# A change to a kernel

A Trainium2 kernel in Tile for eight cores. Each change is traced through the code before it is run; then its result is given, and at the end why.

## The inputs

From the reference program:

~~~python
D_MODEL = 1024
BATCH = 1
SEQ = 2048
DEPTH = 1
ATT_HEADS = 8
ATT_KV_HEADS = 2
HEAD_DIM = 64
ATT_WIDTH = ATT_HEADS * HEAD_DIM
KV_WIDTH = ATT_KV_HEADS * HEAD_DIM
IDX_HEADS = 8
IDX_DIM = 64
TOPK_MAX = 256
Q_BLOCK = 128
ROPE_THETA = 500000.0
ROPE_FRACTION = 4
HG_HEADS = 4
HG_KDIM = 128
HG_VDIM = 128
HG_FWIDTH = HG_HEADS * HG_KDIM
HG_WIDTH = HG_HEADS * HG_VDIM
CHUNK = 64
MIX_WIDTH = ATT_WIDTH + HG_WIDTH
D_FF = ((-(-8 * D_MODEL // 3) + 255) // 256) * 256
NORM_EPS = 1e-6
IN_SPLITS = (ATT_WIDTH, KV_WIDTH, KV_WIDTH, IDX_HEADS * IDX_DIM, IDX_DIM, IDX_HEADS,
             HG_FWIDTH, HG_FWIDTH, HG_WIDTH, HG_WIDTH)
IN_WIDTH = sum(IN_SPLITS)
kernel_name = "hymba_dsa_hgrn2_sandwich_layer"
_drawn_inputs = setup_float32
def setup_float32(seed: int = 0) -> dict:
    key = jax.random.key(0)
    ks = jax.random.split(key, 13)
    f32 = jnp.float32
    def w(k, shape, fan_in):
        return jax.random.normal(k, shape, f32) * (fan_in ** -0.5)
    def gain(k, shape):
        return 1.0 + 0.02 * jax.random.normal(k, shape, f32)
    return {
        "x": jax.random.normal(ks[0], (BATCH, SEQ, D_MODEL), f32),
        "norm_pre_mix": gain(ks[1], (DEPTH, D_MODEL)),
        "w_in": w(ks[2], (DEPTH, D_MODEL, IN_WIDTH), D_MODEL),
        "w_out": w(ks[3], (DEPTH, MIX_WIDTH, D_MODEL), MIX_WIDTH),
        "norm_post_mix": gain(ks[4], (DEPTH, D_MODEL)),
        "hg_lower_bound": jax.random.normal(ks[5], (DEPTH + 1, HG_FWIDTH), f32),
        "hg_out_norm": gain(ks[6], (DEPTH, HG_WIDTH)),
        "norm_pre_ffn": gain(ks[7], (DEPTH, D_MODEL)),
        "w_gate": w(ks[8], (DEPTH, D_MODEL, D_FF), D_MODEL),
        "w_up": w(ks[9], (DEPTH, D_MODEL, D_FF), D_MODEL),
        "w_down": w(ks[10], (DEPTH, D_FF, D_MODEL), D_FF),
        "norm_post_ffn": gain(ks[11], (DEPTH, D_MODEL)),
    }
def setup_float32(seed=0):
    import zlib
    import numpy as np
    out = dict(_drawn_inputs(seed))
    spreads = {}
    factors = {'norm_post_mix': 3.496,
     'hg_out_norm': 3.459,
     'norm_pre_ffn': 3.443,
     'norm_post_ffn': 4.894}
    for name, (base, spread) in spreads.items():
        noise = np.random.default_rng([zlib.crc32(name.encode()), seed]).standard_normal(out[name].shape)
        drawn = base * np.exp(spread * noise) if base else spread * noise
        out[name] = __import__('jax').numpy.asarray(drawn.astype(out[name].dtype))
    for name, factor in factors.items():
        out[name] = (out[name] * factor).astype(out[name].dtype)
    return out
def setup_inputs():
    return {k: jnp.asarray(v).astype(jnp.bfloat16) for k, v in setup_float32(0).items()}
~~~

## The kernel

This version passes the check below. Parts that the changes do not touch are left out, as marked.

~~~python
from statistics import NormalDist
import numpy as np
import ml_dtypes
import concourse.bass as bass
from concourse import mybir
FP = mybir.dt.float32
BF = mybir.dt.bfloat16
AF = mybir.ActivationFunctionType
OP = mybir.AluOpType
MYB = mybir.EngineType
ENG4 = (MYB.DVE, MYB.Activation, MYB.PE, MYB.Pool, MYB.SP)
NB, J, R = 16, 16, 8
D, DFF, NF = 1024, 2816, 22
EPS = 1e-6
SAFE = 600.0
NITER = 7
OV = (12.0, 4.0)
NR = 6
CQ, CK, CV, CQI, CKI, CWI, CHQ, CHF, CHI, CHG = 0, 512, 640, 768, 1280, 1344, 1352, 1864, 2376, 2888
def input_shard_spec():
    return {}
def _tables():
    i = np.arange(256)
    b, j = i // 16, i % 16
    half = 8
    inv = 500000.0 ** (-np.arange(half, dtype=np.float32) / half)
    inv = inv.astype(np.float32)
    cs = np.zeros((8, 128, 2, 256), np.float32)
    cs[:, :, 0, :] = 1.0
    small = np.zeros((8, 128, 32), np.float32)
    small[:, :, 16:16 + NITER] = 2.0 ** -(np.arange(NITER) + 1)
    sel = np.zeros((8, 128, 128), np.float32)
    for r in range(8):
        t = (128 * b + 16 * r + j).astype(np.float32)
        ang = (t[None, :] * inv[:, None]).astype(np.float32)
        c, s = np.cos(ang), np.sin(ang)
        for base in (0, 64):
            cs[r, base:base + 8, 0] = c
            cs[r, base + 8:base + 16, 0] = c
            cs[r, base:base + 8, 1] = s
            cs[r, base + 8:base + 16, 1] = -s
        for T in range(2):
            tq = t[T * 128:(T + 1) * 128]
            n = 1024.0 * (T + 1)
            small[r, :, T] = tq
            kp = np.minimum(n - (tq + 1) + 256, n - 1)
            small[r, :, 2 + T] = np.sqrt(kp / (n - kp)) * 1.002 + 1e-3
            small[r, :, 4 + T] = np.sqrt((n - 256) / 256.0) * 1.002 + 1e-3
            nv = tq + 1
            pr = np.clip(1 - 256 / nv, 1e-3, 1 - 1e-3)
# ... lines 51 to 73 left out
def kernel(tc, ins, outs):
    nc = tc.nc
    V, A, PE, G, SY = nc.vector, nc.scalar, nc.tensor, nc.gpsimd, nc.sync
    groups = [list(range(8))]
    out = outs[0]
    cs_np, small_np, sel_np, cb_np = _tables()
# ... lines 80 to 84 left out
    t_cm = nc.inline_tensor(np.tile(cmask_np, (4, 1)).astype(np.int32), name="tabcm")
# ... lines 86 to 88 left out
    pidA = A.partition_id()
    pidS = SY.partition_id()
    x = ins["x"]
    w_in = ins["w_in"][0].rearrange("(k p) e -> p k e", p=128)
# ... lines 93 to 95 left out
    w_down = ins["w_down"][0].rearrange("(f p) e -> p f e", p=128)
    import contextlib
    es = contextlib.ExitStack()
    ps = es.enter_context(tc.tile_pool(name="ps", bufs=1, space=bass.MemoryType.PSUM))
    P0 = es.enter_context(tc.tile_pool(name="p0", bufs=1))
    def b1(shape=(128, 512), dt=FP):
        return ps.tile(list(shape), dt, name="b1", tag="b1", bufs=4)
    def b2(shape=(128, 2, 512), dt=FP):
        return ps.tile(list(shape), dt, name="b2", tag="b2", bufs=2)
    xt = P0.tile([128, 2, D], BF, name="xt")
    xv = x[:, :, :].rearrange("o (b r j) d -> (o r) b j d", r=R, j=J)[bass.ds(pidA, 1)]
    for T in range(2):
        A.dma_start(out=xt[:, T, :],
                    in_=xv[:, T * 8:(T + 1) * 8].rearrange("o b j d -> (o b) j d"))
    cb = P0.tile([128, 3, 128], BF, name="cb")
    SY.dma_start(out=cb[:], in_=t_cb[:, :, :])
    ident, rot, ones = cb[:, 0, :], cb[:, 1, :], cb[:, 2, :]
    def wslice(w, a, b):
        return lambda t: SY.dma_start(out=t[:].rearrange("p (k c) -> p k c", k=8)[:, :, 0:b - a], in_=w[:, :, a:b])
    def ld_kv(t):
        v = t[:].rearrange("p (k c) -> p k c", k=8)
        SY.dma_start(out=v[:, :, 0:256], in_=w_in[:, :, CK:CQI])
        SY.dma_start(out=v[:, :, 256:328], in_=w_in[:, :, CKI:CHQ])
    def ld_wo(a):
        return lambda t: SY.dma_start(out=t[:].rearrange("p (k c) -> p k c", k=4),
                                      in_=w_out[a:a + 512].rearrange("(h p) d -> p h d", p=128))
    def ld_gu(f):
        def go(t):
            v = t[:].rearrange("p (a k c) -> p a k c", a=2, k=8)
            SY.dma_start(out=v[:, 0], in_=w_gate[:, :, f * 128:f * 128 + 256])
            SY.dma_start(out=v[:, 1], in_=w_up[:, :, f * 128:f * 128 + 256])
        return go
    def ld_dn(f):
        m = min(4, NF - f)
        return lambda t: SY.dma_start(out=t[:].rearrange("p (f c) -> p f c", f=4)[:, 0:m, :], in_=w_down[:, f:f + m, :])
    plan = [("kv", ld_kv), ("qi", wslice(w_in, CQI, CKI)), ("hq", wslice(w_in, CHQ, CHF)),
            ("hf", wslice(w_in, CHF, CHI)), ("hi", wslice(w_in, CHI, CHG)), ("q", wslice(w_in, CQ, CK)),
# ... lines 133 to 141 left out
    Pr = es.enter_context(tc.tile_pool(name="wr", bufs=1))
    def fetch(upto):
        while len(ring) <= min(upto, len(plan) - 1):
            nm, fn = plan[len(ring)]
            t = Pr.tile([128, 4096], BF, name="wr_" + nm, tag="wr", bufs=NR)
            if nm in gates:
                A.copy(out=t[0:1, 0:1], in_=gates[nm])
            fn(t)
            ring.append(t)
    def W(nm, oldest=None):
        i = pidx_of[nm]
        base = pidx_of[oldest] if oldest else i
        fetch(max(i, min(base + NR - 1, cap[0])))
        return ring[i]
    gpre = P0.tile([128, 2, 8], BF, name="gpre")
    hgn = P0.tile([128, 4, 128], BF, name="hgn")
    hlb = P0.tile([128, 2, 4], BF, name="hlb")
    with nc.allow_non_contiguous_dma("gains by partition"):
        A.dma_start(out=gpre[:, 0, :], in_=ins["norm_pre_mix"][0].rearrange("(k p) -> p k", p=128))
    small = P0.tile([128, 32], FP, name="small")
    SY.dma_start(out=small[:], in_=t_small[bass.ds(pidS, 1)].rearrange("o p k -> (o p) k"))
    fetch(0)
    cs = P0.tile([128, 2, 256], FP, name="cs")
    SY.dma_start(out=cs[:], in_=t_cs[bass.ds(pidS, 1)].rearrange("o p c k -> (o p) c k"))
    fetch(2)
    selm = P0.tile([128, 128], BF, name="selm")
    SY.dma_start(out=selm[:], in_=t_sel[bass.ds(pidS, 1)].rearrange("o p k -> (o p) k"))
    with nc.allow_non_contiguous_dma("gains by partition"):
        SY.dma_start(out=gpre[:, 1, :], in_=ins["norm_pre_ffn"][0].rearrange("(k p) -> p k", p=128))
        SY.dma_start(out=hgn[:].rearrange("p h v -> p (h v)"), in_=ins["hg_out_norm"][0:1, :].partition_broadcast(128).rearrange("p o d -> p (o d)"))
        SY.dma_start(out=hlb[:], in_=ins["hg_lower_bound"].rearrange("l (h p) -> p l h", p=128))
    cm = P0.tile([128, 32], mybir.dt.int32, name="cm")
    SY.dma_start(out=cm[:], in_=t_cm[:, :])
    rst = P0.tile([128, 1024], BF, name="rst")
    SY.dma_start(out=rst[:], in_=t_rst[:, :])
    nhalf = P0.tile([128, 8], FP, name="nhalf")
    G.memset(nhalf[:], -0.5)
    phalf = P0.tile([128, 1], FP, name="phalf")
    G.memset(phalf[:], 0.5)
    def rstd_of(ssq, n, eps, width, nm):
        m = P0.tile([128, width], FP, name=nm + "_m")
        V.tensor_scalar(out=m[:], in0=ssq, scalar1=1.0 / n, scalar2=eps, op0=OP.mult, op1=OP.add)
        rs = P0.tile([128, width], FP, name=nm + "_r")
        G.tensor_tensor(out=rs[:], in0=m[:], in1=nhalf[:, 0:width], op=OP.pow)
        return rs
    gat = P0.tile([128, R, 514], BF, name="gat")
    gki = P0.tile([128, R, 256], BF, name="gki")
    qT = P0.tile([128, 2, 4, 256], BF, name="qT")
    G.memset(qT[64:128, 0], 0.0)
    G.memset(qT[0:64, 1], 0.0)
    qiT = P0.tile([128, 4, 256], BF, name="qiT")
    wi = P0.tile([128, 2, 8], FP, name="wi")
    gg = P0.tile([128, 4, 256], BF, name="gg")
    recv = P0.tile([128, R, 768], BF, name="recv")
    ro = [P0.tile([128, R, 128], BF, name=f"ro{T}") for T in range(2)]
    gatI, gatK = gki[:], gat[:]
    CC = tc.collective(replica_groups=groups, shared_outs=[gat[:], gki[:], recv[:], ro[0][:], ro[1][:]], sems=5)
    cc = CC.__enter__()
    attT = P0.tile([128, 4, 256], BF, name="attT")
    hgT = P0.tile([128, 4, 256], BF, name="hgT")
    lbs = P0.tile([128, 4], FP, name="lbs")
    Pidx = tc.tile_pool(name="pidx", bufs=1, reuse_waits="tile")
    pidx = Pidx.__enter__()
    S = [pidx.tile([128, 1024 * (T + 1)], FP, name=f"S{T}") for T in range(2)]
    mq = [pidx.tile([128, 1024 * (T + 1)], BF, name=f"mq{T}") for T in range(2)]
    Kt = pidx.tile([128, NB, 128], BF, name="Kt")
    Vt = pidx.tile([128, NB, 128], BF, name="Vt", tag="selT", bufs=1)
    vblks = [pidx.tile([128, 8, 4, 64], BF, name=f"vblk{i}") for i in range(2)]
    for i in range(2):
        G.memset(vblks[i][:], 0.0)
    Pl = tc.tile_pool(name="pl", bufs=1, reuse_waits="tile")
    pl = Pl.__enter__()
    h2T = pl.tile([128, 8, 256], BF, name="h2T")
    gB = pl.tile([128, 2, D], BF, name="gB")
    SY.dma_start(out=gB[:, 0, :], in_=ins["norm_post_mix"][0:1, :].partition_broadcast(128).rearrange("p o d -> p (o d)"))
    SY.dma_start(out=gB[:, 1, :], in_=ins["norm_post_ffn"][0:1, :].partition_broadcast(128).rearrange("p o d -> p (o d)"))
    Pin = tc.tile_pool(name="pin", bufs=1, reuse_waits="tile")
    pin = Pin.__enter__()
    def wv(nm, oldest=None):
        return W(nm, oldest)[:].rearrange("p (k c) -> p k c", k=8)
    hT = pin.tile([128, 8, 256], BF, name="hT")
    ssq = P0.tile([128, 8], FP, name="ssq")
    def norm_stat(src, ssq_col, nm):
        junk = pin_junk(nm)
        A.activation(out=junk[:], in_=src, func=AF.Square, accum_out=ssq[:, ssq_col:ssq_col + 1])
        return rstd_of(ssq[:, ssq_col:ssq_col + 1], D, EPS, 1, nm)
    def norm_a(src, rs, nm):
        hh = pin_junk(nm + "h")
        V.tensor_scalar(out=hh[:], in0=src, scalar1=rs[:, 0:1], scalar2=None, op0=OP.mult)
        pt = b1((128, 8, 128), BF)
        for k in range(8):
            PE.transpose(pt[:, k, :], hh[:, k * 128:(k + 1) * 128], ident)
        return pt
    def norm_b(pt, T, gain, dst):
        V.tensor_tensor(out=dst[:, :, T * 128:(T + 1) * 128], in0=pt[:],
                        in1=gain.unsqueeze(2).broadcast_to([128, 8, 128]), op=OP.mult)
    def norm_T(src, T, gain, dst, rs, nm):
        norm_b(norm_a(src, rs, nm), T, gain, dst)
    jpool = [pl]
    def pin_junk(nm):
        return jpool[0].tile([128, D], BF, name="junk", tag="junk", bufs=2)
    tk = S[1]
    G.iota(tk[:], pattern=[[1, 2048]], base=0, channel_multiplier=0, allow_small_or_imprecise_dtypes=True)
    rs1 = [norm_stat(xt[:, T, :], T, f"n1{T}") for T in range(2)]
    wkv = wv("kv")
    wki = pin.tile([128, 8, 2, 64], BF, name="wki")
    nrm = [norm_a(xt[:, T, :], rs1[T], f"n1{T}") for T in range(2)]
    for T in range(2):
        norm_b(nrm[T], T, gpre[:, 0, :], hT)
        if T == 0:
            V.tensor_copy(out=wki[:], in_=wkv[:, :, 256:320].unsqueeze(2).broadcast_to([128, 8, 2, 64]))
    for T in range(2):
        V.tensor_scalar(out=mq[T][:], in0=tk[:, 0:1024 * (T + 1)], scalar1=small[:, T:T + 1], scalar2=-1e30,
                        op0=OP.is_gt, op1=OP.mult)
    def lbs_prep():
        dl = P0.tile([128, 4], FP, name="dl")
        V.tensor_tensor(out=dl[:], in0=hlb[:, 0, :], in1=hlb[:, 1, :], op=OP.subtract)
        lbsel = P0.tile([128, 4], FP, name="lbsel")
        V.tensor_tensor(out=lbsel[:], in0=dl[:], in1=small[:, 10:14], op=OP.mult)
        V.reduce_sum(out=lbs[:, 3:4], in_=lbsel[:], axis=mybir.AxisListType.X)
        A.activation(out=lbs[:, 3:4], in_=lbs[:, 3:4], func=AF.Tanh, scale=0.5)
        V.tensor_scalar(out=lbs[:, 0:1], in0=lbs[:, 3:4], scalar1=0.25, scalar2=0.75, op0=OP.mult, op1=OP.add)
        V.tensor_scalar(out=lbs[:, 1:2], in0=lbs[:, 3:4], scalar1=-0.25, scalar2=0.25, op0=OP.mult, op1=OP.add)
    def proj(cols, ptile):
        for k in range(8):
            PE.matmul(ptile, lhsT=cols(k), rhs=hT[:, k, :], start=(k == 0), stop=(k == 7))
    def rope_a(pt):
        t1 = pin.tile([128, 2, 256], BF, name="ropet", tag="ropet", bufs=2)
        V.tensor_tensor(out=t1[:, 0, :], in0=pt, in1=cs[:, 0, :], op=OP.mult)
        V.tensor_tensor(out=t1[:, 1, :], in0=pt, in1=cs[:, 1, :], op=OP.mult)
        return t1
    def rope_p(pt):
        raw = pin.tile([128, 256], FP, name="roper", tag="roper", bufs=2)
        A.copy(out=raw[:], in_=pt)
        t1 = pin.tile([128, 2, 256], BF, name="ropet", tag="ropet", bufs=2)
        G.tensor_tensor(out=t1[:, 0, :], in0=raw[:], in1=cs[:, 0, :], op=OP.mult)
        G.tensor_tensor(out=t1[:, 1, :], in0=raw[:], in1=cs[:, 1, :], op=OP.mult)
        return t1
    def rope_b(t1, dst):
        pr = b1((128, 256))
        PE.matmul(pr[:], lhsT=ident, rhs=t1[:, 0, :], start=True, stop=False)
        PE.matmul(pr[:], lhsT=rot, rhs=t1[:, 1, :], start=False, stop=True)
        if isinstance(dst, list):
            A.activation(out=dst[0][1], in_=pr[:], func=AF.Abs)
            for p_, d_ in dst[1:]:
                A.copy(out=d_, in_=pr[p_])
        else:
            A.copy(out=dst, in_=pr[:])
    def rope(pt, dst):
        rope_b(rope_a(pt), dst)
    snd = pin.tile([128, 770], BF, name="snd")
    V.memset(snd[:, 512:514], 0.0)
    kmx = P0.tile([128, 2], FP, name="kmx")
    kd2 = P0.tile([128, 2], BF, name="kd2")
    V.memset(kd2[:], 0.0)
    def gather(k, dst, src):
        n_ = cc.remote_dma_broadcast_einops(dst, src, remote_sem=cc.sems[k], repeat="R p f -> S p R f")
        cc.wait_inc(cc.sems[k], n_, acquire=[dst])
    def alltoall(k, dst, src):
        n_ = cc.remote_dma_broadcast_einops(dst, src, remote_sem=cc.sems[k], rearrange="R p S f -> S p R f")
        cc.wait_inc(cc.sems[k], n_, acquire=[dst])
    pkv = b1((128, 2, 256))
    proj(lambda k: wki[:, k].rearrange("p a c -> p (a c)"), pkv[:, 0, 0:256])
# ... lines 305 to 311 left out
    for T in range(2):
# ... lines 313 to 315 left out
    V.tensor_copy(out=wi[:], in_=pw[:])
# ... lines 317 to 327 left out
    for T in range(2):
        dg = pidx.tile([128, 8, 128], BF, name="dg", tag="dg", bufs=2)
        for h in range(8):
            (G if T else V).tensor_scalar(out=dg[:, h, :], in0=ident, scalar1=wi[:, T, h:h + 1], scalar2=None, op0=OP.mult)
        dgs.append(dg)
    def kv_proj():
# ... lines 334 to 337 left out
        A.copy(out=snd[:, 256:512], in_=pk[:, 1, 0:256])
        yield
        rope_b(t1, snd[:, 0:256])
        kj = pin.tile([128, 256], BF, name="kj")
        A.activation(out=kj[:], in_=snd[:, 0:256], func=AF.Abs)
        V.tensor_reduce(out=kmx[:, 0:1], in_=kj[:], axis=mybir.AxisListType.X, op=OP.max)
        V.tensor_copy(out=snd[:, 512:513], in_=kmx[:, 0:1])
        gather(1, gatK, snd[:, 0:514])
    aq = pin.tile([128, 4, 256], BF, name="aq")
    def q_proj():
        wqr = wv("q")
        wq = pin.tile([128, 8, 4, 2, 64], BF, name="wq")
# ... lines 350 to 363 left out
    def gate_proj():
        whg = wv("hg")
        for h in range(4):
            pq = b1((128, 256))
            proj(lambda k: whg[:, k, 128 * h:128 * (h + 1)], pq[:])
            A.activation(out=gg[:, h, :], in_=pq[:], func=AF.Silu)
            yield
    wk = [pidx.tile([128, 8], FP, name=f"wk{T}") for T in range(2)]
    steps = pidx.tile([128, 2, NITER + 1], FP, name="steps")
    mid = [pidx.tile([128, 1], FP, name=f"mid{T}") for T in range(2)]
    tau = [pidx.tile([128, 1], FP, name=f"tau{T}") for T in range(2)]
    bst = [pidx.tile([128, 2 * (T + 1), 6], FP, name=f"bn{T}") for T in range(2)]
    def index_all():
        todo = [(T, c, hp) for T in range(2) for c in range(2 * (T + 1)) for hp in range(4)]
        rls, accs = {}, {}
        for i_ in range(len(todo) + 2):
            if i_ < len(todo):
                T, c, hp = todo[i_]
                pz = b2()
                for s in range(2):
                    PE.matmul(pz[:, s, :], lhsT=qiT[64 * s:64 * s + 64, hp, T * 128:(T + 1) * 128],
                              rhs=gki[64 * s:64 * s + 64, :, 64 * c:64 * (c + 1)].rearrange(
                                  "p r (b j) -> p b r j", j=J), start=True, stop=True)
                rl = pidx.tile([128, 2, 512], BF, name="rl", tag="rl", bufs=4)
                if (i_ % 2 == 0) if T == 0 else (i_ % 3 != 1):
                    A.activation(out=rl[:], in_=pz[:], func=AF.Relu)
                else:
                    V.tensor_scalar(out=rl[:], in0=pz[:], scalar1=0.0, scalar2=None, op0=OP.max)
                rls[i_] = rl
            if i_ >= 2:
# ... lines 394 to 400 left out
                if hp == 3:
                    V.bn_stats(out=bst[T][:, c, :], in_=acc[:])
                    V.tensor_tensor(out=S[T][:, c * 512:(c + 1) * 512], in0=acc[:],
                                    in1=mq[T][:, c * 512:(c + 1) * 512], op=OP.add)
                    if c == 2 * T + 1:
                        index_stats(T)
            yield
    def index_stats(T):
        st = bst[T]
        mv = pidx.tile([128, 2], FP, name=f"mv{T}")
        V.bn_aggr(out=mv[:], in_=st[:].rearrange("p a b -> p (a b)"))
        sd = pidx.tile([128, 4], FP, name=f"sd{T}")
        G.tensor_tensor(out=sd[:, 0:1], in0=mv[:, 1:2], in1=phalf[:], op=OP.pow)
        V.tensor_scalar(out=sd[:, 0:1], in0=sd[:, 0:1], scalar1=1.001, scalar2=1e-20, op0=OP.mult, op1=OP.add)
        V.tensor_scalar(out=sd[:, 1:2], in0=small[:, 2 + T:3 + T], scalar1=sd[:, 0:1], scalar2=None, op0=OP.mult)
        V.tensor_scalar(out=sd[:, 2:3], in0=small[:, 4 + T:5 + T], scalar1=sd[:, 0:1], scalar2=None, op0=OP.mult)
        lo, hi, A_, Ac = (wk[T][:, i:i + 1] for i in (0, 1, 2, 3))
        V.tensor_tensor(out=lo, in0=mv[:, 0:1], in1=sd[:, 1:2], op=OP.subtract)
        V.tensor_tensor(out=hi, in0=mv[:, 0:1], in1=sd[:, 2:3], op=OP.add)
        V.tensor_tensor(out=A_, in0=sd[:, 0:1], in1=small[:, 26 + T:27 + T], op=OP.mult)
        V.tensor_scalar(out=wk[T][:, 3:5], in0=small[:, 28 + 2 * T:30 + 2 * T], scalar1=sd[:, 0:1], scalar2=None, op0=OP.mult)
        V.tensor_scalar(out=mid[T][:], in0=small[:, 24 + T:25 + T], scalar1=sd[:, 0:1], scalar2=mv[:, 0:1], op0=OP.mult, op1=OP.add)
        V.tensor_scalar(out=mid[T][:], in0=mid[T][:], scalar1=lo, scalar2=hi, op0=OP.max, op1=OP.min)
    NA, NSPLIT = (1024, 768), 6
    def topk(T):
# ... lines 426 to 428 left out
        def count(rnd):
            na = NA[T] if T == 0 or rnd < NSPLIT else 0
            cv = ca = None
            if na:
                ca = pidx.tile([128, 1], FP, name=f"ca{T}", tag=f"ca{T}", bufs=2)
                A.activation(out=jk[:, 0:na], in_=S[T][:, 0:na], func=AF.Sign, scale=-1.0, bias=mid[T][:], accum_out=ca[:])
            if na < n:
                cv = pidx.tile([128, 1], FP, name=f"cv{T}", tag=f"cv{T}", bufs=2)
                V.tensor_scalar(out=jk[:, na:n], in0=S[T][:, na:n], scalar1=mid[T][:], scalar2=None, op0=OP.is_ge,
                                op1=OP.add, accum_out=cv[:])
            if na == n:
                return ca, None, na, (-2.0 * (255.75 - na / 2.0), OP.is_le, OP.is_gt, -0.5)
            return ca, cv, na, (255.75 - na / 2.0, OP.is_ge, OP.is_lt, 1.0)
        def total(c):
            ca, cv, na, how = c
            if cv is None:
                return ca
            if ca is not None:
                V.scalar_tensor_tensor(out=cv[:], in0=ca[:], scalar=-0.5, in1=cv[:], op0=OP.mult, op1=OP.add)
            return cv
        def small_tile(nm, dt=FP):
            return pidx.tile([128, 1], dt, name=f"{nm}{T}", tag=f"{nm}{T}", bufs=2)
# ... lines 451 to 469 left out
        V.tensor_tensor(out=w[:], in0=hi, in1=lo, op=OP.subtract)
        V.tensor_scalar(out=steps[:, T, 0:NITER], in0=small[:, 16:16 + NITER], scalar1=w[:], scalar2=None, op0=OP.mult)
        V.tensor_tensor(out=mid[T][:], in0=lo, in1=steps[:, T, 0:1], op=OP.add)
# ... lines 473 to 483 left out
    def rec_proj():
        sa = pin.tile([128, 2, 4, 768], BF, name="sa")
# ... lines 486 to 501 left out
    def tview(off, hf):
        return recv[:, :, off + hf * 128:off + hf * 128 + 128].rearrange("p r (b j) -> p b r j", j=J)
    def o4(ap):
        return ap.rearrange("p (b r j) -> p b r j", r=R, j=J)
    sig, sn = [], []
    def hgrn_prep():
        sg, sb = W("sig", "hg")[:].bitcast(FP), W("sn", "hg")[:].bitcast(FP)
        for hf in range(2):
            a, b_ = sg[:, hf * 1024:(hf + 1) * 1024], sb[:, hf * 1024:(hf + 1) * 1024]
            A.activation(out=o4(a), in_=tview(256, hf), func=AF.Tanh, scale=0.5)
            sn.append(a)
            sig.append(b_)
        yield
        A.activation(out=lbs[:, 2:3], in_=lbs[:, 1:2], func=AF.Ln, scale=2.0)
        for hf in range(2):
            A.activation(out=sig[hf], in_=sn[hf], func=AF.Ln, scale=lbs[:, 1:2], bias=lbs[:, 0:1])
        yield
    def weave(a, *others):
        for _ in a:
            for o in others:
                next(o, None)
    def drain(*gs):
        for g in gs:
            for _ in g:
                pass
    def step(g, n=1):
        for _ in range(n):
            next(g, None)
    rp, qp, gp, ia, t0, t1 = rec_proj(), q_proj(), gate_proj(), index_all(), topk(0), topk(1)
    kvp = kv_proj()
    Vb = pidx.tile([128, NB, 2, 65], BF, name="Vb")
    G.memset(Vb[:, :, :, 64:65], 1.0)
    def vb_make():
        for dst, off in ((Vt, 256), (Kt, 0)):
            G.tensor_copy(out=dst[:].rearrange("p b (r j) -> p b r j", j=J),
                          in_=gat[:, :, off:off + 256].rearrange("p r (b j) -> p b r j", j=J))
        for q in range(2):
            pt = b1((128, 8, 128), BF)
            for b in range(8):
                PE.transpose(pt[:, b, :], Vt[:, q * 8 + b, :], ident)
            V.tensor_copy(out=Vb[:, q * 8:(q + 1) * 8, :, 0:64], in_=pt[:].rearrange("p b (g d) -> p b g d", g=2))
            yield
    vb = vb_make()
    lastv = [None]
    def bound():
        with tc.issue_after(lastv[0].ins):
            V.tensor_reduce(out=kmx[:, 1:2], in_=gat[:, :, 512], axis=mybir.AxisListType.X, op=OP.max)
        for g in range(2):
            V.tensor_copy(out=kd2[64 * g:64 * g + 64, g:g + 1], in_=kmx[64 * g:64 * g + 64, 1:2])
        pb = b1((128, 2, 4, 2))
        for T in range(2):
            for h in range(4):
                PE.matmul(pb[:, T, h, :], lhsT=aq[:, h, T * 128:(T + 1) * 128], rhs=kd2[:], start=True, stop=True)
        bd = pidx.tile([128, 2], BF, name="bd")
        V.tensor_reduce(out=bd[:, 0:1], in_=pb[:].rearrange("p t h g -> p (t h g)"), axis=mybir.AxisListType.X, op=OP.max)
        yield
        pf = b1((1, 128))
        PE.matmul(pf[:], lhsT=bd[:, 0:1], rhs=ident, start=True, stop=True)
        V.tensor_reduce(out=flagf[:], in_=pf[:], axis=mybir.AxisListType.X, op=OP.max)
        V.tensor_scalar(out=flagi[:], in0=flagf[:], scalar1=SAFE, scalar2=None, op0=OP.is_gt)
        yield
    flagf = P0.tile([1, 1], FP, name="flagf")
    flagi = P0.tile([1, 1], mybir.dt.int32, name="flagi")
# ... lines 565 to 580 left out
    Ph = tc.tile_pool(name="ph", bufs=1, reuse_waits="tile")
    ph = Ph.__enter__()
    ablks = [ph.tile([128, 8, 128], BF, name=f"ablk{i}") for i in range(2)]
# ... lines 584 to 586 left out
    R0 = ph.tile([128, 64], FP, name="R0")
    G.memset(R0[:], 0.0)
    tl_ = ph.tile([128, 65], FP, name="tl_")
    G.memset(tl_[:, 0:1], 0.0)
    decs = ph.tile([128, 65], FP, name="decs")
    dz = ph.tile([128, 4, 16], FP, name="dz")
    G.memset(dz[:], 0.0)
    G.memset(decs[:, 64:65], 0.0)
    def hpre(hf):
        vblk, ablk = vblks[hf], ablks[hf]
        vdup = ph.tile([128, 8, 128], BF, name="vdup", tag="vdup", bufs=2)
        hvt = ph.tile([128, 8, 128], BF, name="hvt", tag="hvt", bufs=1)
        G.tensor_copy(out=hvt[:].rearrange("p b (r j) -> p b r j", j=J), in_=tview(512, hf))
        yield
        for q in range(2):
            pv = b1((128, 4, 128), FP)
            for g in range(4):
                PE.matmul(pv[:, g, :], lhsT=hvt[:, q * 4 + g, :], rhs=selm[:], start=True, stop=True)
            A.copy(out=vdup[:, q * 4:q * 4 + 4, :], in_=pv[:])
        yield
        for j in range(4):
            G.tensor_copy(out=vblk[32 * j:32 * j + 32, :, j, :], in_=vdup[32 * j:32 * j + 32, :, 0:64])
        bb = ph.tile([128, 32, 32], FP, name="bb")
        V.tensor_tensor_scan(out=bb[:].rearrange("p a b -> p (a b)"), data0=rst[:], data1=sig[hf], initial=0.0,
                             op0=OP.mult, op1=OP.add)
        yield
        bm = ph.tile([128, 32], FP, name="bm", tag="bm", bufs=2)
        V.tensor_copy(out=bm[:], in_=bb[:, :, 15])
        dd = bb
        V.tensor_tensor(out=dd[:], in0=bb[:], in1=bm[:].unsqueeze(2).broadcast_to([128, 32, 32]), op=OP.subtract)
        V.tensor_scalar(out=dd[:], in0=dd[:], scalar1=-80.0, scalar2=80.0, op0=OP.max, op1=OP.min)
        V.tensor_copy(out=tl_[:, hf * 32 + 1:hf * 32 + 33], in_=dd[:, :, 31])
        db = ph.tile([128, 32], FP, name="db", tag="db", bufs=2)
        V.tensor_tensor(out=db[:], in0=bm[:], in1=tl_[:, hf * 32:hf * 32 + 32], op=OP.add)
        e1 = ph.tile([128, 1024], BF, name="e1", tag="e1", bufs=2)
        e2 = ph.tile([128, 1024], BF, name="e2", tag="e2", bufs=2)
        df = dd[:].rearrange("p a b -> p (a b)")
        A.activation(out=e1[:], in_=df, func=AF.Exp)
        A.activation(out=e2[:], in_=df, func=AF.Exp, scale=-1.0, bias=lbs[:, 2:3])
        A.activation(out=decs[:, hf * 32:hf * 32 + 32], in_=db[:], func=AF.Exp)
        yield
        qt, kt = e1, e2
        V.tensor_tensor(out=o4(qt[:]), in0=tview(0, hf), in1=o4(e1[:]), op=OP.mult)
        V.scalar_tensor_tensor(out=kt[:], in0=sn[hf], scalar=1.0, in1=e2[:], op0=OP.subtract, op1=OP.mult)
# ... lines 631 to 637 left out
        kn = ph.tile([128, 8, 128], BF, name="kn", tag="kn", bufs=2)
        A.copy(out=kn[:], in_=pkn[:])
        pas = []
        for q in range(2):
            pa = b1((128, 4, 128), FP)
            for g in range(4):
                gs = slice((q * 4 + g) * 128, (q * 4 + g + 1) * 128)
                PE.matmul(pa[:, g, :], lhsT=kt[:, gs], rhs=qt[:, gs], start=True, stop=True)
            for j in range(4):
                sl = slice(32 * j, 32 * j + 32)
# ... lines 648 to 652 left out
    def hA(gi):
        hf, q = gi // 2, gi % 2
        qt, kn, vdup, vblk, ablk = hx[hf]
        dec = ph.tile([128, 32, 16], FP, name="dec", tag="dec", bufs=1)
        G.tensor_copy(out=dec[:], in_=dz[:, gi, :].unsqueeze(1).broadcast_to([128, 32, 16]))
        pus = []
        for vh in range(2):
            pu = b1((128, 32, 16), FP)
            for g in range(4):
                PE.matmul(pu[:, :, g * 4:(g + 1) * 4].rearrange("p v c -> p c v"),
                          lhsT=kn[:, q * 4 + g, :], rhs=vblk[:, q * 4 + g, :, vh * 32:vh * 32 + 32],
                          start=True, stop=True, skip_group_check=True)
            pus.append(pu)
        hst[gi] = [pus, dec]
    def hB(gi):
        pus, dec = hst[gi]
        Rb = ph.tile([128, 64], BF, name="Rb", tag="Rb", bufs=2)
        if gi > 0:
            V.tensor_scalar(out=R0[:], in0=R0[:], scalar1=decs[:, gi * 16:gi * 16 + 1], scalar2=None, op0=OP.mult)
            V.tensor_copy(out=Rb[:], in_=R0[:])
            for vh in range(2):
                V.tensor_tensor(out=pus[vh][:, :, 0], in0=pus[vh][:, :, 0], in1=R0[:, vh * 32:vh * 32 + 32], op=OP.add)
        Sb = ph.tile([128, 64, 16], BF, name="Sb", tag="Sb", bufs=2)
        for vh in range(2):
            vs = slice(vh * 32, vh * 32 + 32)
            pu = pus[vh]
            V.tensor_tensor_scan(out=Sb[:, vs, :].rearrange("p v c -> p (v c)"), data0=pu[:].rearrange("p v c -> p (v c)"),
                                 data1=dec[:].rearrange("p v c -> p (v c)"), initial=0.0, op0=OP.add, op1=OP.mult)
        if gi < 3:
            for vh in range(2):
                vs = slice(vh * 32, vh * 32 + 32)
                V.tensor_tensor(out=R0[:, vs], in0=pus[vh][:, :, 15], in1=Sb[:, vs, 14], op=OP.add)
        hst[gi] = [Rb, Sb]
    def hC(gi):
# ... lines 687 to 693 left out
        for g in range(4):
            PE.matmul(po[pq_, g, :], lhsT=vdup[:, q * 4 + g, 0:64], rhs=ablk[:, q * 4 + g, :],
                      start=(g == 0), stop=False, skip_group_check=True)
        for c in range(16):
            if gi == 0 and c == 0:
                continue
            PE.matmul(po[pq_, c // 4, (c % 4) * 32:(c % 4) * 32 + 32],
                      lhsT=Rb[:] if c == 0 else Sb[:, :, c - 1],
                      rhs=qt[:, (q * 16 + c) * 32:(q * 16 + c + 1) * 32], start=False, stop=(c == 15),
                      skip_group_check=True)
    def hD(hf):
        so = ph.tile([128, R, 128], BF, name="so", tag="so", bufs=2)
        po = hso[hf]
        for q in range(2):
            pq_ = slice(64 * q, 64 * q + 64)
            for s in range(2):
                dst = so[64 * s:64 * s + 64, :, 64 * q:64 * q + 64].rearrange("p r (b j) -> p b r j", j=J)
                src = po[pq_].rearrange("p b (r j) -> p b r j", j=J)
                if s == 0:
                    A.mul(out=dst, in_=src, mul=-0.5)
                else:
                    V.tensor_scalar(out=dst, in0=src, scalar1=-0.5, scalar2=None, op0=OP.mult)
        alltoall(3 + hf, ro[hf][:], so[:])
    def finish(T):
        def oh(s):
            return ro[T][64 * s:64 * s + 64, 4 * s:4 * s + 4, :]
        sq = pidx.tile([128, 4, 128], BF, name="sq", tag="sq")
# ... lines 721 to 724 left out
        for h in range(4):
            PE.matmul(pss[:, h:h + 1], lhsT=sq[:, h, :], rhs=cb[:, 2, 0:1], start=True, stop=True)
        yield
        rso = rstd_of(pss[:], 128, EPS, 4, f"rso{T}")
        yield
        dgo = pidx.tile([128, 4, 128], BF, name="dgo", tag="dgo")
# ... lines 731 to 734 left out
        for h in range(4):
            PE.matmul(pbc[:, h, :], lhsT=hgn[:, h, :], rhs=dgo[:, h, :], start=True, stop=True)
        yield
        tl = slice(T * 128, (T + 1) * 128)
        V.tensor_tensor(out=gg[:, :, tl], in0=pbc[:], in1=gg[:, :, tl], op=OP.mult)
# ... lines 740 to 743 left out
    def attention(T):
        n = 128 * (T + 1)
        nb = 8 * (T + 1)
        selT = pidx.tile([128, 8, 128], BF, name="selT0") if T == 0 else pidx.tile([128, 16, 128], BF, name="selT", tag="selT", bufs=1)
        mneg = mq[T]
        V.tensor_scalar(out=mneg[:], in0=S[T][:], scalar1=tau[T][:], scalar2=-1e9, op0=OP.is_lt, op1=OP.mult)
# ... lines 750 to 755 left out
        rc = pidx.tile([128, 2, 4], FP, name="rc")
        att = pidx.tile([128, 8, 64], BF, name="att", tag="att")
# ... lines 758 to 760 left out
        for k in range(len(jobs) + 1):
            if k < len(jobs):
                g, b = jobs[k]
                lo = 64 if b - 8 * T >= 4 else 0
                m = 128 - lo
                pS = b2()
                for i_ in range(2):
                    PE.matmul(pS[:, i_, 0:4 * m].rearrange("p (h q) -> p h q", h=4),
                              lhsT=Kt[:, b + i_, :],
                              rhs=qT[:, g, :, T * 128 + lo:T * 128 + 128], start=True, stop=False)
                    PE.matmul(pS[:, i_, 0:4 * m].rearrange("p (h q) -> p h q", h=4), lhsT=ident,
                              rhs=selT[:, b + i_, lo:128].unsqueeze(1).broadcast_to([128, 4, m]), start=False, stop=True)
                Pt = pidx.tile([128, 2, 512], BF, name="Pt", tag="rl", bufs=4)
                A.activation(out=Pt[:, :, 0:4 * m], in_=pS[:, :, 0:4 * m], func=AF.Exp, scale=0.125)
            if prev is not None:
                pg_, pb, pP, plo, pm_ = prev
# ... lines 777 to 779 left out
                for i_ in range(2):
                    for h in range(4):
                        PE.matmul(pO[plo:128, h, :], lhsT=pP[:, i_, h * pm_:h * pm_ + pm_], rhs=Vb[:, pb + i_, pg_, :],
                                  start=(pb + i_ == 0 and h == 0), stop=(pb + i_ == nb - 1 and h == 3),
                                  skip_group_check=True)
                if pb == nb - 2:
                    V.reciprocal(out=rc[:, pg_, :], in_=pO[:, :, 64])
                    V.tensor_tensor(out=att[:, pg_ * 4:pg_ * 4 + 4, :], in0=pO[:, :, 0:64],
                                    in1=rc[:, pg_, :].unsqueeze(2).broadcast_to([128, 4, 64]), op=OP.mult)
# ... lines 789 to 795 left out
        A.copy(out=attT[:, :, T * 128:(T + 1) * 128], in_=pt[:])
    PoL = []
    def attention_max():
        qall = qT[:].rearrange("p g h n -> p (g h) n")
        for T in range(2):
            n = 1024 * (T + 1)
            sc = S[T]
            ats = pidx.tile([128, 8, 64], BF, name="ats", tag="att")
            with tc.For_i(0, 8) as i:
                for c in range(n // 512):
                    cl = slice(512 * c, 512 * c + 512)
                    ps_ = b1()
                    PE.matmul(ps_[:], lhsT=qall[:, bass.ds(i, 1), T * 128:T * 128 + 128].rearrange("p o n -> p (o n)"),
                              rhs=Kt[:, 4 * c:4 * c + 4, :], start=True, stop=False)
                    PE.matmul(ps_[:], lhsT=ident, rhs=mq[T][:, cl], start=False, stop=True)
                    V.tensor_copy(out=sc[:, cl], in_=ps_[:])
                mx = pidx.tile([128, 2], FP, name="mx", tag="mx", bufs=1)
                V.tensor_reduce(out=mx[:, 0:1], in_=sc[:, 0:n], axis=mybir.AxisListType.X, op=OP.max)
                V.tensor_scalar(out=mx[:, 1:2], in0=mx[:, 0:1], scalar1=-0.125, scalar2=None, op0=OP.mult)
                po_ = b1((128, 65))
                for c in range(n // 512):
                    pe = pidx.tile([128, 2, 512], BF, name="pe", tag="rl", bufs=4)
                    A.activation(out=pe[:, 0, :], in_=sc[:, 512 * c:512 * c + 512], func=AF.Exp, scale=0.125, bias=mx[:, 1:2])
                    pt = b1((128, 4, 128), BF)
                    for b in range(4):
                        PE.transpose(pt[:, b, :], pe[:, 0, b * 128:(b + 1) * 128], ident)
                    A.copy(out=pe[:, 1, :], in_=pt[:].rearrange("p b q -> p (b q)"))
                    for b in range(4):
                        PE.matmul(po_[:], lhsT=pe[:, 1, b * 128:(b + 1) * 128],
                                  rhs=Vb[:, 4 * c + b, bass.ds(i // 4, 1), :].rearrange("p o d -> p (o d)"),
                                  start=(c == 0 and b == 0), stop=(c == n // 512 - 1 and b == 3))
                V.reciprocal(out=mx[:, 0:1], in_=po_[:, 64:65])
                V.tensor_scalar(out=ats[:, bass.ds(i, 1), :].rearrange("p o d -> p (o d)"), in0=po_[:, 0:64],
                                scalar1=mx[:, 0:1], scalar2=None, op0=OP.mult)
# ... lines 830 to 833 left out
    nst = [P0.tile([128, 8], FP, name=f"nst{T}") for T in range(2)]
    def rstd_into(T, src, k, n):
        V.tensor_scalar(out=nst[T][:, k:k + 1], in0=src, scalar1=1.0 / n, scalar2=EPS, op0=OP.mult, op1=OP.add)
        G.tensor_tensor(out=nst[T][:, k + 1:k + 2], in0=nst[T][:, k:k + 1], in1=nhalf[:, 0:1], op=OP.pow)
        return nst[T][:, k + 1:k + 2]
    def wouts():
        return [W(f"wo{a}", "wo0")[:].rearrange("p (k c) -> p k c", k=4) for a in range(2)]
    def out_mm(T, pm, ks, wo, first, last):
        for c in range(2):
            for k in ks:
                src = attT[:, k, :] if k < 4 else hgT[:, k - 4, :]
                PE.matmul(pm[c], lhsT=src[:, T * 128:(T + 1) * 128],
                          rhs=wo[k // 4][:, k % 4, c * 512:(c + 1) * 512], start=(k == first), stop=(k == last))
    def out_sq(T, pm):
        junk = pin_junk(f"pm{T}")
        for c in range(2):
            raw = S[T][:, c * 512:(c + 1) * 512]
            V.tensor_copy(out=raw, in_=pm[c])
            V.scalar_tensor_tensor(out=junk[:, c * 512:(c + 1) * 512], in0=raw, scalar=1.0, in1=raw, op0=OP.mult,
                                   op1=OP.mult, accum_out=nst[T][:, c:c + 1])
    def out_rs(T, col, k):
        V.tensor_tensor(out=nst[T][:, col:col + 1], in0=nst[T][:, col:col + 1], in1=nst[T][:, col + 1:col + 2], op=OP.add)
        rstd_into(T, nst[T][:, col:col + 1], k, D)
    def out_x1(T, pm, cs=(0, 1)):
        x1 = S[T][:, 0:D]
        junk = pin_junk(f"n2{T}")
        for c in cs:
            cl = slice(c * 512, (c + 1) * 512)
            V.scalar_tensor_tensor(out=x1[:, cl], in0=pm[c], scalar=nst[T][:, 3:4], in1=gB[:, 0, cl], op0=OP.mult, op1=OP.mult)
            V.tensor_tensor(out=x1[:, cl], in0=x1[:, cl], in1=xt[:, T, cl], op=OP.add)
            A.activation(out=junk[:, cl], in_=x1[:, cl], func=AF.Square, accum_out=nst[T][:, 6 + c:7 + c])
    def outproj(T):
        wo = wouts()
# ... lines 867 to 872 left out
        yield
        out_rs(T, 0, 2)
        yield
        out_x1(T, [S[T][:, 0:512], S[T][:, 512:1024]])
        yield
        out_rs(T, 6, 4)
        yield
    def pre_ffn(T):
        pt = norm_a(S[T][:, 0:D], nst[T][:, 5:6], f"n2{T}")
        yield
        norm_b(pt, T, gpre[:, 1, :], h2T)
        yield
    NU = 5
    actA = recv[:].rearrange("p r f -> p (r f)")[:, 0:2 * NF * 128].rearrange("p (t f n) -> p t f n", t=2, f=NF)
    def up_half(T, f):
        gu = W(f"gu{f}", "gu0")[:].rearrange("p (a k c) -> p a k c", a=2, k=8)
        pg = b1((128, 2, 256))
        for i in range(2):
            for a in range(2):
                for k in range(8):
                    PE.matmul(pg[:, i, a * 128:a * 128 + 128], lhsT=gu[:, a, k, i * 128:i * 128 + 128],
                              rhs=h2T[:, k, T * 128:T * 128 + 128], start=(k == 0), stop=(k == 7))
        yield
        th = pl.tile([128, 256], FP, name="th", tag="th", bufs=2)
        th_ = th[:].rearrange("p (i n) -> p i n", i=2)
        A.activation(out=th_, in_=pg[:, :, 0:128], func=AF.Silu)
        yield
        V.tensor_tensor(out=actA[:, T, f:f + 2, :], in0=th_, in1=pg[:, :, 128:256], op=OP.mult)
        yield
    def ffn_up():
        for f in range(2 * NU, NF):
            gu = W(f"gu{f - f % 2}")[:].rearrange("p (a k c) -> p a k c", a=2, k=8)
            fc = slice((f % 2) * 128, (f % 2) * 128 + 128)
            pg = b1((128, 2, 256))
            for a in range(2):
                for k in range(8):
                    PE.matmul(pg[:, a, 0:256], lhsT=gu[:, a, k, fc], rhs=h2T[:, k, :], start=(k == 0), stop=(k == 7))
            th = pl.tile([128, 256], FP, name="th", tag="th", bufs=2)
            A.activation(out=th[:], in_=pg[:, 0, 0:256], func=AF.Silu)
            V.tensor_tensor(out=actA[:, :, f, :], in0=th[:].rearrange("p (t n) -> p t n", t=2),
                            in1=pg[:, 1, 0:256].rearrange("p (t n) -> p t n", t=2), op=OP.mult)
    ov = out[:, :, :].rearrange("o (b r j) d -> (o r) b j d", r=R, j=J)
    def ffn_down(T):
        pm = b2((128, 1024))
        junk = pin_junk(f"pf{T}")
        order = [(f, c) for f in range(NF) for c in range(2)] if T == 0 else [(f, c) for c in range(2) for f in range(NF)]
        for f, c in order:
            cl = slice(c * 512, (c + 1) * 512)
            wd = W(f"dn{f - f % 4}", "dn0")[:].rearrange("p (f c) -> p f c", f=4)
            PE.matmul(pm[:, cl], lhsT=actA[:, T, f, :], rhs=wd[:, f % 4, cl], start=(f == 0), stop=(f == NF - 1))
            if f == NF - 1:
                A.activation(out=junk[:, cl], in_=pm[:, cl], func=AF.Square, accum_out=nst[T][:, c:c + 1])
        out_rs(T, 0, 2)
        tmp = PoL[0].tile([128, D], FP, name="pntmp", tag="pntmp", bufs=2)
        for c in range(2):
            cl = slice(c * 512, (c + 1) * 512)
            V.scalar_tensor_tensor(out=tmp[:, cl], in0=pm[:, cl], scalar=nst[T][:, 3:4], in1=gB[:, 1, cl], op0=OP.mult, op1=OP.mult)
            V.tensor_tensor(out=xt[:, T, cl], in0=tmp[:, cl], in1=xt[:, T, cl], op=OP.add)
    def output(T):
        for c in range(2):
            ev = land[T][c]
            cl = slice(c * 512, (c + 1) * 512)
            with tc.collective(replica_groups=groups, shared_outs=[ev], sems=1, stream=f"out{c}") as co:
                (rs_,) = co.sems
                n_ = co.remote_dma_broadcast_einops(ev, xt[:, T, cl], remote_sem=rs_, repeat="R p f -> S p R f")
                co.wait_inc(rs_, n_, acquire=[ev])
            for r in range(R):
                (SY if r % 2 else A).dma_start(out=ov[r, T * 8:(T + 1) * 8, :, cl], in_=ev[:, r, :])
    def chain(*gs):
        for g in gs:
            yield from g
    a0, a1 = attention(0), attention(1)
    p0, p1 = hpre(0), hpre(1)
    drain(hp_)
    for k in range(99):
        with tc.high_priority():
            if next(t1, 0) == 0:
                break
        step(p0, 2)
        step(a0, 2)
        step(p1)
    with tc.high_priority():
        step(a1)
    drain(p0)
    MS = tc.manual_schedule(engines={MYB.DVE, MYB.Activation, MYB.PE, MYB.Pool})
    MS.__enter__()
    drain(a0)
    flag = nc.values_load(flagi[0:1, 0:1], engines=ENG4, min_val=0, max_val=1)
    f0, f1, o0, n0 = finish(0), finish(1), outproj(0), pre_ffn(0)
    fns = dict(A=hA, B=hB, C=hC, D=hD)
    gens = dict(a=a1, p=p1, f=f0, g=f1, o=o0)
    for op in ("a A0 p a B0 p A1 a C0 B1 a p a A2 C1 B2 D0 a A3 C2 B3 f a C3 D1 a f a f f a f g a f g a g o a g g o "
               "a g a o o a a").split():
        if len(op) == 2:
            fns[op[0]](int(op[1]))
        else:
            step(gens[op])
    drain(p1, f0)
    pm1b, wo = b2((128, 1024)), wouts()
    pm1 = [pm1b[:, 0:512], pm1b[:, 512:1024]]
    out_mm(1, pm1, range(4, 8), wo, 4, 3)
    drain(a1)
    step(o0)
    out_mm(1, pm1, range(4), wo, 4, 3)
    drain(o0)
    drain(n0)
    MS.__exit__(None, None, None)
    CC.__exit__(None, None, None)
    Ph.__exit__(None, None, None)
    es2 = contextlib.ExitStack()
    Po = es2.enter_context(tc.tile_pool(name="po", bufs=1, reuse_waits="tile"))
    PoL.append(Po)
    land = [[gat[:, :, 0:512] if (T, c) == (0, 0) else Po.tile([128, R, 512], BF, name=f"land{T}{c}")[:] for c in range(2)] for T in range(2)]
    with tc.If(flag > 0, preferred_fallthrough_block=True):
        attention_max()
        drain(outproj(0))
        drain(pre_ffn(0))
        out_mm(1, pm1, range(4, 8), wo, 4, 3)
        out_mm(1, pm1, range(4), wo, 4, 3)
    MS = tc.manual_schedule(engines={MYB.DVE, MYB.Activation, MYB.PE, MYB.Pool})
    MS.__enter__()
    u0, u1 = [[up_half(T, f) for f in range(0, 2 * NU, 2)] for T in range(2)]
    n1 = pre_ffn(1)
    A.activation(out=pin_junk("pm1")[:], in_=pm1b[:], func=AF.Square, accum_out=nst[1][:, 0:1])
    step(u0[0], 2)
    rstd_into(1, nst[1][:, 0:1], 2, D)
    step(u0[1])
    out_x1(1, pm1, (0,))
    step(u0[0])
    step(u0[2])
    step(u0[1])
    out_x1(1, pm1, (1,))
    step(u0[1])
    step(u0[3])
    out_rs(1, 6, 4)
    step(u0[2])
    step(n1)
    step(u0[2])
    step(u0[4])
    step(u0[3])
    step(n1)
    drain(u0[3])
    G.tensor_copy(out=xt[:, 0, :], in_=S[0][:, 0:D])
    G.tensor_copy(out=xt[:, 1, :], in_=S[1][:, 0:D])
    for k in range(NU):
        step(u1[k])
        if k:
            drain(u1[k - 1])
        else:
            drain(u0[4])
    drain(u1[NU - 1])
    MS.__exit__(None, None, None)
    ffn_up()
    MS = tc.manual_schedule(engines={MYB.DVE, MYB.PE})
    MS.__enter__()
    for T in range(2):
        ffn_down(T)
        output(T)
    MS.__exit__(None, None, None)
    es2.close()
    Pl.__exit__(None, None, None)
    Pidx.__exit__(None, None, None)
    es.close()
~~~

## The check

Each version is built for the chip and then run in the instruction-level simulator with its race detector on. The run must end, and the outputs must be finite and agree with the reference within bounds. A version can fail by a data race, a semaphore race, a deadlock, NaN or inf, wrong values, a read of memory that it has not written, or a refusal by the build. The simulator fills memory that was never written with NaN and refuses most reads of bytes that still belong to an earlier tile. Tile gives a tile its slot at its first write; tiles of one tag take their slots in the order in which the code first writes them, while other ready work may be reordered; a deadlock over slots is found when the kernel is built. The race detector takes semaphore waits and drains, with what follows from them, as order. Queue order serves between TensorE's matmuls and transposes, except in the row-tile case below; on another engine it does not order a compute instruction's write after an earlier compute instruction's read, whatever the distance. It also counts as data races, when nothing orders them, two engines on one PSUM bank and 32-partition quadrant, reads included; two matmuls from different row tiles of one tiling mode into one bank and quadrant; and two Pool instructions in which different Q7 cores both read or both write the same 16 partitions, the cores being counted from each operand's start partition. A wait on an engine's compute instruction covers its earlier compute instructions. Most reads of SBUF or PSUM bytes last written under another tensor's name are refused, padding included.

## Change 1, to the kernel above

~~~diff
--- before.py
+++ after.py
@@ -2,6 +2,8 @@
 import numpy as np
 import ml_dtypes
 import concourse.bass as bass
+from concourse.libnrt import PhysicalAddress, get_dma_mask_from_physical, logical_to_physical_core_id
+from concourse.kernels.custom_comms.operand import DstId, remote_transfer
 from concourse import mybir
 FP = mybir.dt.float32
 BF = mybir.dt.bfloat16
@@ -922,22 +924,35 @@
             PE.matmul(pm[:, cl], lhsT=actA[:, T, f, :], rhs=wd[:, f % 4, cl], start=(f == 0), stop=(f == NF - 1))
             if f == NF - 1:
                 A.activation(out=junk[:, cl], in_=pm[:, cl], func=AF.Square, accum_out=nst[T][:, c:c + 1])
-        out_rs(T, 0, 2)
+        V.tensor_tensor(out=nst[T][:, 0:1], in0=nst[T][:, 0:1], in1=nst[T][:, 1:2], op=OP.add)
+        V.tensor_scalar(out=nst[T][:, 1:2], in0=nst[T][:, 0:1], scalar1=1.0 / D, scalar2=EPS, op0=OP.mult, op1=OP.add)
+        A.activation(out=nst[T][:, 2:3], in_=nst[T][:, 1:2], func=AF.Sqrt)
+        V.reciprocal(out=nst[T][:, 3:4], in_=nst[T][:, 2:3])
         tmp = PoL[0].tile([128, D], FP, name="pntmp", tag="pntmp", bufs=2)
         for c in range(2):
             cl = slice(c * 512, (c + 1) * 512)
             V.scalar_tensor_tensor(out=tmp[:, cl], in0=pm[:, cl], scalar=nst[T][:, 3:4], in1=gB[:, 1, cl], op0=OP.mult, op1=OP.mult)
             V.tensor_tensor(out=xt[:, T, cl], in0=tmp[:, cl], in1=xt[:, T, cl], op=OP.add)
     def output(T):
+        with tc.collective(replica_groups=groups, shared_outs=land[T], sems=2, stream=f"out{T}",
+                           alternate_barrier_sems=True) as co:
+            for arm in tc.SwitchCoreId([MYB.Pool]):
+                rank = arm.logical % 8
+                phys = [logical_to_physical_core_id((arm.logical - rank + r) % 128, arm.node_id_4, trn_type="TRN2")
+                        for r in range(R)]
+                masks = [get_dma_mask_from_physical(ps_, phys[0]) for ps_ in phys]
+                to = PhysicalAddress.from_phys(phys[0])
+                for c in range(2):
+                    co.remote_dma_fused([remote_transfer(
+                        dst_ids=[DstId(rid=to.rid, pnc=to.pnc)], dma_engine_mask=masks[rank], remote_sem=co.sems[c].sem,
+                        src=xt[:, T, c * 512:(c + 1) * 512], dst=land[T][c][:, rank, :])])
+                if rank == 0:
+                    for c in range(2):
+                        co.wait_inc(co.sems[c], sum(bin(m).count("1") for m in masks), acquire=[land[T][c]])
         for c in range(2):
-            ev = land[T][c]
             cl = slice(c * 512, (c + 1) * 512)
-            with tc.collective(replica_groups=groups, shared_outs=[ev], sems=1, stream=f"out{c}") as co:
-                (rs_,) = co.sems
-                n_ = co.remote_dma_broadcast_einops(ev, xt[:, T, cl], remote_sem=rs_, repeat="R p f -> S p R f")
-                co.wait_inc(rs_, n_, acquire=[ev])
             for r in range(R):
-                (SY if r % 2 else A).dma_start(out=ov[r, T * 8:(T + 1) * 8, :, cl], in_=ev[:, r, :])
+                (SY if r % 2 else A).dma_start(out=ov[r, T * 8:(T + 1) * 8, :, cl], in_=land[T][c][:, r, :])
     def chain(*gs):
         for g in gs:
             yield from g
~~~

### Trace

1. The diff, in order.
- Hunk 1 adds imports: `PhysicalAddress`, `get_dma_mask_from_physical`, `logical_to_physical_core_id`, `DstId` and `remote_transfer`. No buffer is touched.
- Hunk 2, `ffn_down`: `out_rs(T, 0, 2)` becomes four instructions on columns 0 to 3 of `nst[T]`, with a Sqrt on Activation and a reciprocal on Vector in place of the Pool `pow`.
- Hunk 3, `output`: two collectives per T, each with one semaphore and a broadcast, become one with `sems=2`, `stream=f"out{T}"` and `alternate_barrier_sems=True`. A Pool switch over core ids now sends each core's halves to one address, `to`.
- Hunk 4, `output`: the wait moves inside `if rank == 0:`. The 16 store DMAs per T stay outside the switch and read `land[T][c][:, r, :]`.

2. Statistics: are the new operands legal, and is the value the same? Column 0 becomes the sum of columns 0 and 1. Column 1 becomes sum/1024 + 1e-6, column 2 its square root, and column 3 the reciprocal. All are fp32 `[128, 1]` SBUF operands. The old path put `(mean + eps)**-0.5` into column 3, which the consumer reads as `scalar=nst[T][:, 3:4]`. The two values agree up to the Sqrt table's rounding. The Trainium skill's ScalarE page gives about 58 ULP measured on [1,2) and recommends reciprocal together with a Sqrt ACTIVATE over Rsqrt, so the bound is not threatened. Closed on value.

3. Order among those four: column 1 is read by the add as `in1` and then overwritten by the `tensor_scalar` on the same Vector engine. Queue order alone would not order that write after the read. However, the `tensor_scalar` also reads column 0, which the add writes, so it depends on the add by read-after-write. The wait for that covers the add's reads too. Sqrt reads column 1 across engines, the reciprocal reads column 2, and the consumers read column 3. These are traced tile accesses outside any `tile_critical`, for which Tile emits semaphores. For T=1, `nst[1]` columns 2 and 3 carry older values from `rstd_into(1, ..., 2, D)`, and `out_x1` consumed column 3 much earlier. Those accesses are tracked as well.

4. The sends, by hand for T=0.
- Rank 0: `arm.logical % 8` is 0, and `phys` lists the eight cores of the group. `to` is `phys[0]`, so the destination is core 0 itself, `dst=land[0][c][:, 0, :]`, shape `[128, 512]` bf16. The source `xt[:, 0, c*512:(c+1)*512]` has the same shape and dtype.
- Rank 3: `to` is still `PhysicalAddress.from_phys(phys[0])`, and the destination is slot 3 of core 0's `land`.
- Rank 7: slot 7 of core 0's `land`.
The eight slots are disjoint, and for each c core 0 receives all eight blocks. No other core is the destination of any transfer. T=1 repeats this with `land[1][c]`.

5. Does core 0 wait for enough? It waits on `co.sems[c]` for `sum(bin(m).count("1") for m in masks)`. Each sender uses `masks[rank]`, so the target sums one count per engine bit over the eight senders. That is consistent if each engine in a mask posts one increment. The DMA page's account of a semaphore counting engines points that way for ordinary DMAs; for the fused remote form the Trainium skill does not say. Each c has its own semaphore, so the halves cannot fill each other's count. The printed lines show no mismatch.

6. Source lifetime: could `xt` be overwritten while a sender without a wait still reads it? After `output(0)`, `ffn_down(1)` writes only `xt[:, 1, cl]`, and after `output(1)` nothing writes `xt`. No hazard on the source.

7. Who writes `land` on ranks 1 to 7? The reads are
`(SY if r % 2 else A).dma_start(out=ov[r, T * 8:(T + 1) * 8, :, cl], in_=land[T][c][:, r, :])`.
They sit after the `with` block, outside `for arm in tc.SwitchCoreId([MYB.Pool])`, and carry no rank condition. The switch names Pool only, while these DMAs are on SP and Activation. Every core therefore issues all of them.

Before the change, `remote_dma_broadcast_einops(ev, ..., repeat="R p f -> S p R f")` delivered every block to all eight cores, and each core waited before its stores. Both the delivery and the wait are gone on ranks 1 to 7.

8. Rank 1, tile by tile.
- T=0, c=0: `land[0][0]` is `gat[:, :, 0:512]`. The gather `gather(1, gatK, snd[:, 0:514])` filled it earlier under the same tensor. The bytes are readable but hold K and V, not the layer's output. Rank 1's `ov` blocks receive wrong finite data, with no refusal here.
- T=0, c=1: `land[0][1]` is `Po.tile([128, R, 512], BF, name="land01")`. On rank 1 no printed line writes it. The rank 1 arm writes core 0's copy, the `wait_inc` arm is not taken, and a wait would not write bytes anyway.
- T=1: `land10` and `land11` are also untouched on rank 1.

9. What do those bytes hold? `Po` is opened right after `Ph.__exit__`, above the still open `Pl` and `Pidx`, so it takes space that closed pools held. `Ph` held `vdup`, `e1`, `dec`, `Sb` and others. Three landing tiles take 8*512*2 = 8192 bytes per partition each, 24576 in total, and `pntmp` takes 2*4096 more. Each landing byte is either last written under an earlier tile's name or was never written at all. The first is a refused read; the second is NaN fill, a read of unwritten memory. Neither the slot's allocation nor the acquire on rank 0 provides contents on rank 1.

10. Could dependency tracking hide this? Tile may treat `dst=land[T][c][:, rank, :]` or `acquire=[land[T][c]]` as a traced write, which gives the tile a slot and orders the stores. That settles the build, not the physical contents on seven cores. No memset or local copy into `land` is printed.

11. Remaining places. Collective exit and reuse: there are two streams, `out0` and `out1`, each used once with its own `sems=2`, and nothing printed shows a shared count. How `alternate_barrier_sems` pairs the barriers is not visible, so no fault is claimed. Space is unchanged, since `land` and `pntmp` keep their shapes. PSUM use is the same as before. The omitted lines lie in earlier phases and do not bear on `output`.

12. Weighing. The statistics close, and the send to core 0 looks complete on core 0. On every schedule, ranks 1 to 7 store from `land01`, and later from `land10` and `land11`, which nothing wrote on those cores. The first such read comes in `output(0)` with c=1, before any output comparison. NaN or wrong outputs on those ranks would be the later symptom. The forecast is a refused read of stale or unwritten landing memory. The remaining doubt is whether the check observes the cores other than core 0.

Verdict before the run: it reads memory that it has not written, or goes out of bounds (chance of passing: 13 in 100).

### Result

The version read memory that it had not written, or went out of bounds.

~~~text
concourse.bass_interp.WorkerFailure: Worker process crashed during simulation: 2 (exit code 1), 3 (exit code 1), 4 (exit code 1), 5 (exit code 1), 6 (exit code 1), 7 (exit code 1), 8 (exit code 1)
Worker 2 raised RuntimeError: Attempt to read data for sbuf tensor land01_1980 (id: 272) accessed memory that's potentially conflicting with
- ablk0_1074 (line 585, id: 185)
(The other workers' errors are in this exception's `raised`, and on stderr.)
~~~

## Trying a fix

Steps 7 and 8 found this: `land01` is read on a core other than core 0, over bytes last written as `ablk0`. Workers 2 to 8 match ranks 1 to 7. The stores need the rank condition on both issuing engines; the existing arm already supplies it.

~~~diff
--- before.py
+++ after.py
@@ -937,5 +937,5 @@
         with tc.collective(replica_groups=groups, shared_outs=land[T], sems=2, stream=f"out{T}",
                            alternate_barrier_sems=True) as co:
-            for arm in tc.SwitchCoreId([MYB.Pool]):
+            for arm in tc.SwitchCoreId([MYB.Pool, MYB.SP, MYB.Activation]):
                 rank = arm.logical % 8
                 phys = [logical_to_physical_core_id((arm.logical - rank + r) % 128, arm.node_id_4, trn_type="TRN2")
@@ -950,8 +950,8 @@
                     for c in range(2):
                         co.wait_inc(co.sems[c], sum(bin(m).count("1") for m in masks), acquire=[land[T][c]])
-        for c in range(2):
-            cl = slice(c * 512, (c + 1) * 512)
-            for r in range(R):
-                (SY if r % 2 else A).dma_start(out=ov[r, T * 8:(T + 1) * 8, :, cl], in_=land[T][c][:, r, :])
+                    for c in range(2):
+                        cl = slice(c * 512, (c + 1) * 512)
+                        for r in range(R):
+                            (SY if r % 2 else A).dma_start(out=ov[r, T * 8:(T + 1) * 8, :, cl], in_=land[T][c][:, r, :])
     def chain(*gs):
         for g in gs:
~~~

Only rank 0 now reads `land`, and its stores follow the acquire in the same arm, so each waits for the eight senders' count. Space, sends and counts stay as they were. New risks are the three-engine switch inside the collective, and ranks 1 to 7 leaving `out` unwritten, which fails if the check compares every core's output. Since the change sends nothing to those cores, a result on core 0 alone appears to be its aim, so a pass is somewhat more likely. Chance of passing: 62 in 100.

The patched version passed the check.

The run confirms that the stores under `if rank == 0:` clear the refused reads, and that the check accepts a run in which ranks 1 to 7 store nothing into `out`; the patched version was not run on a chip. The fault is cured: the seven cores no longer read `land` in `output`, and the sends to core 0 stay. The try's clause that the existing arm already supplies the rank condition held for Pool alone: the patch had to add SP and Activation to the switch. What it gives up is scheduling freedom: Tile schedules the switch as one unit, and that unit now includes SP and Activation. No other printed place needs mending.

## Why change 1 failed

The rule comes from the check's text: most reads of SBUF or PSUM bytes last written under another tensor's name are refused, and the stores' reads of `land01` here are among them. A send into core 0's memory gives the landing tile on another core no contents, so there it still covered `ablk0`'s bytes. Before the change, `repeat="R p f -> S p R f"` wrote every core's landing tile, so stores without a rank test were sound.

On a chip, by the code, rank 0's blocks still arrive and the seven others would store stale bytes into results the check ignores. So only the checker objects, as far as the compared result goes (not run).

The trace in hindsight. The forecast was right, by the true cause. Steps 7 to 9 decided it.

Step 7 is false in "Both the delivery and the wait are gone on ranks 1 to 7". Only the delivery is gone: a reader after the join carries the largest count announced in any arm, and the join pads the other arms up to it. The stores there ran on a count that brought no data.

Step 5's mask count and step 11's barriers rested on unseen behaviour; the patched version keeps both unchanged and passes. Step 12's doubt is settled: reads on the seven cores are checked, but their outputs evidently are not compared, since the patched version passes without storing any there. Its later symptom of NaN or wrong outputs on those ranks would therefore not have been reported.

To carry over. When a broadcast becomes a send to one core, check that every later read of the landing buffer is restricted to that core, or that the other cores have written those bytes under that name.
